# A change to a kernel

A Trainium2 kernel in Tile for eight cores. Each change is traced through the code before it is run; then its result is given, and at the end why.

## The inputs

From the reference program:

~~~python
D_MODEL = 1024
BATCH = 1
SEQ = 256
DEPTH = 2
CONV_WIDTH = 512
CONV_A_K = 3
N_HEADS = 8
HEAD_DIM = 64
ATTN_WIDTH = N_HEADS * HEAD_DIM
ROT_DIM = HEAD_DIM // 4
ROPE_THETA = 500000.0
MOBA_BLOCK = 256
MOBA_TOPK = 3
Q_CHUNK = 64
LRU_WIDTH = 512
LRU_BLOCKS = 8
LRU_BLOCK_DIM = LRU_WIDTH // LRU_BLOCKS
CONV_C_K = 4
LRU_C = 8.0
N_BRANCHES = 3
IN_COLS = 3 * CONV_WIDTH + 3 * ATTN_WIDTH + 2 * LRU_WIDTH + N_BRANCHES * D_MODEL
D_FF = 2816
N_EXPERTS = 8
TOP_K = 2
EXPERT_FF = 3584
EPS = 1e-6
NEG = -1e30
kernel_name = "hybrid_gated_conv_moba_rglru_moe"
_drawn_inputs = setup_float32
def setup_float32(seed: int = 0) -> dict:
    key = jax.random.key(0)
    ks = iter(jax.random.split(key, 32))
    L = DEPTH
    n_dense = (DEPTH + 1) // 2
    n_moe = DEPTH // 2
    def nrm(shape, fan_in):
        return jax.random.normal(next(ks), shape, jnp.float32) * (fan_in ** -0.5)
    def gain(shape):
        return 1.0 + 0.02 * jax.random.normal(next(ks), shape, jnp.float32)
    def bias(shape):
        return 0.02 * jax.random.normal(next(ks), shape, jnp.float32)
    a0 = jax.random.uniform(next(ks), (L, LRU_WIDTH), jnp.float32, 0.9, 0.999)
    return {
        "x": jax.random.normal(next(ks), (BATCH, SEQ, D_MODEL), jnp.float32),
        "norm_mix": gain((L, D_MODEL)),
        "w_in": nrm((L, D_MODEL, IN_COLS), D_MODEL),
        "conv_a_w": nrm((L, CONV_A_K, CONV_WIDTH), CONV_A_K),
        "wo_a": nrm((L, CONV_WIDTH, D_MODEL), CONV_WIDTH),
        "q_norm": gain((L, HEAD_DIM)),
        "k_norm": gain((L, HEAD_DIM)),
        "wo_b": nrm((L, ATTN_WIDTH, D_MODEL), ATTN_WIDTH),
        "conv_c_w": nrm((L, CONV_C_K, LRU_WIDTH), CONV_C_K),
        "conv_c_b": bias((L, LRU_WIDTH)),
        "rg_w_r": nrm((L, LRU_BLOCKS, LRU_BLOCK_DIM, LRU_BLOCK_DIM), LRU_BLOCK_DIM),
        "rg_b_r": bias((L, LRU_WIDTH)),
        "rg_w_i": nrm((L, LRU_BLOCKS, LRU_BLOCK_DIM, LRU_BLOCK_DIM), LRU_BLOCK_DIM),
        "rg_b_i": bias((L, LRU_WIDTH)),
        "rg_lambda": jnp.log(a0 / (1.0 - a0)),
        "wo_c": nrm((L, LRU_WIDTH, D_MODEL), LRU_WIDTH),
        "w_o": nrm((L, D_MODEL, D_MODEL), D_MODEL),
        "norm_ffn": gain((L, D_MODEL)),
        "ffn_w_gate": nrm((n_dense, D_MODEL, D_FF), D_MODEL),
        "ffn_w_up": nrm((n_dense, D_MODEL, D_FF), D_MODEL),
        "ffn_w_down": nrm((n_dense, D_FF, D_MODEL), D_FF),
        "moe_router": nrm((n_moe, D_MODEL, N_EXPERTS), D_MODEL),
        "moe_w_gate": nrm((n_moe, N_EXPERTS, D_MODEL, EXPERT_FF), D_MODEL),
        "moe_w_up": nrm((n_moe, N_EXPERTS, D_MODEL, EXPERT_FF), D_MODEL),
        "moe_w_down": nrm((n_moe, N_EXPERTS, EXPERT_FF, D_MODEL), EXPERT_FF),
    }
def setup_float32(seed=0):
    import zlib
    import numpy as np
    out = dict(_drawn_inputs(seed))
    spreads = {}
    factors = {'q_norm': 4.356, 'k_norm': 6.474, 'rg_b_r': 8.0, 'rg_b_i': 6.767}
    for name, (base, spread) in spreads.items():
        noise = np.random.default_rng([zlib.crc32(name.encode()), seed]).standard_normal(out[name].shape)
        drawn = base * np.exp(spread * noise) if base else spread * noise
        out[name] = __import__('jax').numpy.asarray(drawn.astype(out[name].dtype))
    for name, factor in factors.items():
        out[name] = (out[name] * factor).astype(out[name].dtype)
    return out
def setup_inputs():
    return {k: jnp.asarray(v).astype(jnp.bfloat16) for k, v in setup_float32(0).items()}
~~~

## The kernel

This version passes the check below.

~~~python
import numpy as np
import concourse.bass as bass
from concourse import mybir
from concourse.masks import make_identity, make_causal_mask
BF = mybir.dt.bfloat16
F16 = mybir.dt.float16
F32 = mybir.dt.float32
A = mybir.AluOpType
ACT = mybir.ActivationFunctionType
AX = mybir.AxisListType
C8 = ("core_a", "core_b", "hbm")
GROUPS = [list(range(8))]
def input_shard_spec():
    return {
        "conv_a_w": (None, None, C8),
        "conv_c_w": (None, None, C8),
        "conv_c_b": (None, C8),
        "rg_w_r": (None, C8, None, None),
        "rg_w_i": (None, C8, None, None),
        "rg_b_r": (None, C8),
        "rg_b_i": (None, C8),
        "rg_lambda": (None, C8),
        "wo_a": (None, None, C8),
        "wo_b": (None, None, C8),
        "wo_c": (None, None, C8),
        "w_o": (None, C8, None),
        "ffn_w_gate": (None, None, C8),
        "ffn_w_up": (None, None, C8),
        "ffn_w_down": (None, C8, None),
        "moe_w_gate": (None, C8, None, None),
        "moe_w_up": (None, C8, None, None),
        "moe_w_down": (None, C8, None, None),
    }
def rope_tables():
    inv = 500000.0 ** (-np.arange(0, 16, 2, dtype=np.float64) / 16)
    ang = (np.arange(256)[:, None] * inv[None, :]).T
    c, s = np.cos(ang), np.sin(ang)
    return np.stack([np.concatenate([c, c]), np.concatenate([s, -s])], axis=1).astype(np.float32)
def perm_blocks():
    t = np.zeros((128, 128), np.float16)
    for o in (0, 64):
        for j in range(8):
            t[o + 8 + j, o + j] = 1.0
            t[o + j, o + 8 + j] = 1.0
    return t
def kernel(tc, ins, outs):
    from contextlib import ExitStack
    with ExitStack() as es:
        _body(tc, ins, outs, es)
def _body(tc, ins, outs, es):
    nc = tc.nc
    V, S, G, T = nc.vector, nc.scalar, nc.gpsimd, nc.tensor
    const = es.enter_context(tc.sbuf_pool(name="const", bufs=1))
    sb = es.enter_context(tc.sbuf_pool(name="sb", bufs=1))
    sb2 = es.enter_context(tc.sbuf_pool(name="sb2", bufs=2))
    big = es.enter_context(tc.sbuf_pool(name="big", bufs=1))
    ps = es.enter_context(tc.psum_pool(name="ps", bufs=8))
    MO, WO, XO, XEND = 0, 81920, 114688, 143360
    YO, YEND = XEND, XEND + 30720
    xcur = [XO]
    def xt(shape, dt, name):
        n = 1
        for v in shape[1:]:
            n *= v
        n *= 4 if dt == F32 else 2
        n = (n + 31) // 32 * 32
        o = xcur[0]
        assert o + n <= XEND, (name, o + n)
        xcur[0] = o + n
        return big.tile(shape, dt, name=name, offset=o)
    def yt(shape, dt, name, off):
        n = 1
        for v in shape[1:]:
            n *= v
        n *= 4 if dt == F32 else 2
        assert YO + off + n <= YEND, name
        return big.tile(shape, dt, name=name, offset=YO + off)
    stream = []
    DEEP = 2.8
    def wdma(out, in_, us):
        i = nc.sync.dma_start(out=out, in_=in_)
        acc = 0.0
        for prev, pus in reversed(stream):
            if acc >= DEEP:
                tc.add_manual_dep(i.ins, prev.ins.name,
                                  mybir.DependencyInfo(mybir.DependencyClass.Sync, mybir.DependencyReason.DATA),
                                  reason="stream depth")
                break
            acc += pus
        stream.append((i, us))
        return i
    def bank(name, dt=F32, n=512, p=128):
        return ps.tile([128, 512 if dt == F32 else 1024], dt, name=name, tag="b")
    parm = const.tile([16, 128], BF, name="parm")
    nc.sync.dma_start(out=parm[:], in_=ins["norm_mix"].rearrange("l (k p) -> (l k) p", p=128))
    x = ins["x"][0]
    x_tok = [xt([128, 1024], BF, "x_tok%d" % i) for i in range(2)]
    for i in range(2):
        wdma(x_tok[i][:], x[128 * i:128 * i + 128, :], 0.8)
    pid = nc.sync.partition_id()
    w_in = ins["w_in"]
    wi, wo, wo2 = {}, {}, {}
    def load_win(l):
        wi[l] = [big.tile([128, 8, 2, 64], BF, name="wi%d" % j, offset=WO + 2048 * j) for j in range(7)]
        main = w_in[l, :, 0:4096].rearrange("(k p) (s r c) -> p k s r c", p=128, s=8, r=8)
        for j, s in enumerate((3, 4, 2, 6, 0, 7, 1, 5)):
            wdma(wi[l][j // 2][:, :, j % 2, :], main[:, :, s, bass.ds(pid, 1), :].rearrange("p k r c -> p k (r c)"), 0.73)
        gat = w_in[l, :, 4096:7168].rearrange("(k p) (b r c) -> p k b r c", p=128, b=3, r=8)
        for b in range(3):
            wdma(wi[l][4 + b][:].rearrange("p k a c -> p k (a c)"),
                 gat[:, :, b, bass.ds(pid, 1), :].rearrange("p k r c -> p k (r c)"), 1.46)
    def load_wo(l):
        wo[l] = sb.tile([128, 3, 4, 128], BF, name="wo")
        for b, n in ((0, "wo_a"), (2, "wo_c"), (1, "wo_b")):
            wdma(wo[l][:, b], ins[n][l].rearrange("(q j) n -> q j n", j=4), 0.4)
        wo2[l] = sb.tile([128, 1024], BF, name="wo2")
        wdma(wo2[l][:], ins["w_o"][l], 0.8)
    load_win(0)
    x_own = xt([32, 1024], BF, "x_own")
    nc.sync.dma_start(out=x_own[:], in_=x[bass.ds(pid * 32, 32), :])
    load_wo(0)
    identb = const.tile([128, 128], BF, name="identb")
    make_identity(nc, identb[:])
    identh = const.tile([128, 128], F16, name="identh")
    V.tensor_copy(identh[:], identb[:])
    identf = const.tile([128, 128], F32, name="identf")
    par = const.tile([48, 128], BF, name="par")
    V.memset(par[:], 0.0)
    G.dma_start(out=par[16:18, 0:64], in_=ins["q_norm"][:, :])
    G.dma_start(out=par[16:18, 64:128], in_=ins["k_norm"][:, :])
    G.dma_start(out=par[0:8, 64:128], in_=ins["conv_c_w"].rearrange("l k c -> (l k) c"))
    for l in range(2):
        G.dma_start(out=par[4 * l + 1:4 * l + 4, 0:64], in_=ins["conv_a_w"][l])
    for j, n in enumerate(("conv_c_b", "rg_b_r", "rg_b_i", "rg_lambda")):
        G.dma_start(out=par[8 + 2 * j:10 + 2 * j, 64:128], in_=ins[n][:, :])
    G.dma_start(out=par[32:48, :], in_=ins["norm_ffn"].rearrange("l (k p) -> (l k) p", p=128))
    rt = nc.inline_tensor(rope_tables(), name="rope_tab")
    rope = const.tile([128, 2, 256], F32, name="rope")
    G.memset(rope[:, 0, :], 1.0)
    G.memset(rope[:, 1, :], 0.0)
    for o in (0, 64):
        G.dma_start(out=rope[o:o + 16, :, :], in_=rt[:])
    pbt = nc.inline_tensor(perm_blocks(), name="perm_blk")
    perm = const.tile([128, 128], F16, name="perm")
    G.dma_start(out=perm[:], in_=pbt[:])
    rgw = const.tile([128, 2, 2, 64], BF, name="rgw")
    for j, n in enumerate(("rg_w_r", "rg_w_i")):
        G.dma_start(out=rgw[64:128, :, j, :], in_=ins[n][:, 0].rearrange("l i c -> i l c"))
    router = const.tile([128, 8, 8], BF, name="router")
    G.dma_start(out=router[:], in_=ins["moe_router"][0].rearrange("(k p) e -> p k e", p=128))
    pin = nc.inline_tensor(np.arange(8, dtype=np.float32)[:, None] * np.ones((1, 128), np.float32), name="pid_rows")
    pidv = const.tile([128, 1], F32, name="pidv")
    nc.sync.dma_start(out=pidv[:], in_=pin[bass.ds(pid, 1), :].rearrange("o p -> p o"))
    mask = const.tile([128, 128], BF, name="mask")
    make_causal_mask(nc, mask[:], -1e30)
    ones = const.tile([128, 128], BF, name="ones")
    V.memset(ones[:], 1.0)
    onesf = const.tile([128, 128], F32, name="onesf")
    G.memset(onesf[:], 1.0)
    blk2 = const.tile([128, 2], BF, name="blk2")
    V.memset(blk2[:], 0.0)
    V.memset(blk2[0:64, 0:1], 1.0)
    V.memset(blk2[64:128, 1:2], 1.0)
    tri = const.tile([128, 128], BF, name="tri")
    G.memset(tri[:], 1.0)
    G.affine_select(out=tri[:], in_=tri[:], compare_op=A.is_ge, fill=0.0, base=0, pattern=[[1, 128]], channel_multiplier=-1)
    iot = const.tile([128, 256], F16, name="iot")
    G.iota(iot[:], pattern=[[1, 256]], base=1, channel_multiplier=0, allow_small_or_imprecise_dtypes=True)
    zeros = const.tile([128, 512], BF, name="zeros")
    G.memset(zeros[:], 0.0)
    onehot = const.tile([128, 8], F32, name="onehot")
    V.tensor_scalar(onehot[:], iot[:, 0:8], -1.0, pidv[:, 0:1], A.add, A.is_equal)
    g32 = const.tile([128, 4, 8], F32, name="g32")
    pm = bank("pm", BF)
    T.transpose(pm[:, 0:16], parm[:], identb[0:16, 0:16])
    V.tensor_scalar(g32[:, 0:2, :].rearrange("p a b -> p (a b)"), pm[:, 0:16], 32.0, None, A.mult)
    kc = const.tile([128, 3], F32, name="kc")
    for j, v in enumerate((1024 * 1e-6, 64 * 1e-6, 0.0)):
        V.memset(kc[:, j:j + 1], v)
    def rsqrt(out, tmp, in_, j):
        S.activation(tmp, in_, ACT.Sqrt, bias=kc[:, j:j + 1])
        V.reciprocal(out, tmp)
    def exchange(dst, src, **kw):
        with tc.collective(replica_groups=GROUPS, shared_outs=[dst], sems=1) as cc:
            (recv,) = cc.sems
            inc = cc.remote_dma_broadcast_einops(dst, src, remote_sem=recv, **kw)
            cc.wait_inc(recv, inc, acquire=[dst])
    ss = sb.tile([128, 2], F32, name="ss")
    rs = sb.tile([128, 2], F32, name="rs")
    junk = xt([128, 1024], F32, "junk")
    hn = [xt([128, 1024], F16, "hn%d" % i) for i in range(2)]
    hT = sb.tile([128, 8, 8, 32], F16, name="hT")
    V.scalar_tensor_tensor(junk[:], x_tok[0][:], 1.0, x_tok[0][:], A.mult, A.mult, accum_out=ss[:, 0:1])
    S.activation(hn[1][:], x_tok[1][:], ACT.Square, accum_out=ss[:, 1:2])
    for i in range(2):
        rsqrt(rs[:, i:i + 1], ss[:, i:i + 1], ss[:, i:i + 1], 0)
        V.tensor_scalar(hn[i][:], x_tok[i][:], rs[:, i:i + 1], None, A.mult)
        tb = [bank("tb", F16) for _ in range(2)]
        for k in range(8):
            T.transpose(tb[k % 2][:, 128 * (k // 2):128 * (k // 2) + 128], hn[i][:, 128 * k:128 * k + 128], identh[:])
        for k in range(8):
            dst = hT[:, 4 * i:4 * i + 4, k, :]
            src = tb[k % 2][:, 128 * (k // 2):128 * (k // 2) + 128].rearrange("p (r t) -> p r t", r=4)
            if k % 2 == 0:
                V.tensor_scalar(dst, src, g32[:, 0, k:k + 1], None, A.mult)
            else:
                S.activation(dst, src, ACT.Copy, scale=g32[:, 0, k:k + 1])
    xb = bank("xb", BF)
    for k in range(8):
        T.transpose(xb[:, 32 * k:32 * k + 32], x_own[:, 128 * k:128 * k + 128], identb[0:32, 0:32])
    xT = const.tile([128, 8, 32], F32, name="xT")
    V.tensor_copy(xT[:].rearrange("p a b -> p (a b)"), xb[:, 0:256])
    V.tensor_copy(identf[:], identb[:])
    pp = bank("pp", BF)
    T.transpose(pp[:, 0:48], par[:], identb[0:48, 0:48])
    parT = const.tile([128, 48], F32, name="parT")
    V.tensor_copy(parT[:], pp[:, 0:48])
    qkgain = const.tile([128, 2], F32, name="qkgain")
    V.tensor_scalar(qkgain[:], parT[:, 16:18], 8.0, None, A.mult)
    V.tensor_scalar(g32[:, 2:4, :].rearrange("p a b -> p (a b)"), parT[:, 32:48], 32.0, None, A.mult)
    diag = const.tile([128, 2, 4, 128], BF, name="diag")
    for l in range(2):
        for k in range(4):
            G.tensor_scalar(diag[:, l, k, :], identb[:], parT[:, 4 * l + k:4 * l + k + 1], None, A.mult)
    H = slice(64, 128)
    hb = const.tile([128, 4], F32, name="hb")
    V.tensor_scalar(hb[H], parT[H, 10:14], 0.5, None, A.mult)
    cpos = const.tile([128, 2], F32, name="cpos")
    cneg = const.tile([128, 2], F32, name="cneg")
    lam = const.tile([128, 4, 2], F32, name="lam")
    V.tensor_copy(lam[H, 0, :], parT[H, 14:16])
    S.activation(lam[H, 1], lam[H, 0], ACT.Abs)
    S.activation(lam[H, 2], lam[H, 1], ACT.Exp, scale=-1.0)
    V.tensor_scalar(lam[H, 2], lam[H, 2], 1.0, None, A.add)
    S.activation(lam[H, 3], lam[H, 2], ACT.Ln)
    V.tensor_scalar(lam[H, 1], lam[H, 0], -1.0, 0.0, A.mult, A.max)
    V.tensor_tensor(lam[H, 3], lam[H, 3], lam[H, 1], A.add)
    V.tensor_scalar(cpos[H], lam[H, 3], 4.0, None, A.mult)
    V.tensor_scalar(cneg[H], lam[H, 3], -4.0, None, A.mult)
    def norm_T(gi, dt=F16):
        sq = sb.tile([128, 8, 32], BF, name="sq")
        S.activation(sq[:], xT[:], ACT.Square)
        xg = sb.tile([128, 8, 32], F32, name="xg")
        V.tensor_tensor(xg[:], xT[:], g32[:, gi, :].unsqueeze(2).broadcast_to([128, 8, 32]), A.mult)
        sp = bank("sp")
        for k in range(8):
            T.matmul(sp[:, 0:32], ones[:], sq[:, k, :], start=(k == 0), stop=(k == 7))
        rr = sb.tile([128, 32], F32, name="rr")
        rsqrt(rr[:], rr[:], sp[:, 0:32], 0)
        h = sb.tile([128, 8, 32], dt, name="h_own")
        V.tensor_tensor(h[:], xg[:], rr[:].unsqueeze(1).broadcast_to([128, 8, 32]), A.mult)
        return h
    def gather_h(h):
        hT = sb.tile([128, 8, 8, 32], F16, name="hT")
        exchange(hT[:].rearrange("p a b c -> p a (b c)"), h[:].rearrange("p b c -> p (b c)"), repeat="R p f -> S p R f")
        return hT
    def send_partials(pb, nb=4):
        n = 2 * nb
        snd = yt([128, 8, n, 32], F16, "snd%d" % n, 10240 if n == 8 else 26624)
        for i in range(nb):
            dst = snd[:, :, 2 * i:2 * i + 2, :]
            src = pb[i][:].rearrange("p (c s t) -> p s c t", c=2, s=8)
            if i % 2 == 0:
                V.tensor_copy(dst, src)
            else:
                S.copy(dst, src)
        rcv = yt([128, 8, 32 * n], F16, "rcv%d" % n, 14336 if n == 8 else 28672)
        exchange(rcv[:], snd[:].rearrange("p s c t -> p s (c t)"), rearrange="R p S f -> S p R f")
        return rcv
    def add_partials(rcv, c0=0, nb=4):
        n = 2 * nb
        rp = bank("rp")
        for r in range(8):
            T.matmul(rp[:, 0:32 * n], identh[:], rcv[:, r, :], start=(r == 0), stop=(r == 7))
        xf = xT[:, c0:c0 + n, :].rearrange("p a b -> p (a b)")
        V.tensor_tensor(xf, xf, rp[:, 0:32 * n], A.add)
    def mixer(l, hT):
        w = wi[l]
        xcur[0] = XO
        def proj(out, j):
            for k in range(8):
                T.matmul(out, w[j][:, k].rearrange("p a c -> p (a c)"), hT[:, :, k, :], start=(k == 0), stop=(k == 7))
        P2 = lambda n, dt=F32: xt([128, 256], dt, n)
        rg = xt([128, 2, 256], F32, "rg")
        for j in range(2):
            G.tensor_scalar(rg[:, j, :], rope[:, j, :], qkgain[:, l:l + 1], None, A.mult)
        U = xt([128, 260], F16, "U")
        G.memset(U[:, 0:3], 0.0)
        gate = xt([128, 3, 256], F16, "gate")
        b0, b1, b2, b3 = bank("b0"), bank("b1"), bank("b2"), bank("b3")
        proj(b0[:, 0:256], 0)
        proj(b1[:, 0:256], 1)
        proj(b2[:, 0:256], 2)
        aq, c1, s1 = P2("aq", BF), P2("c1", F16), P2("s1", F16)
        S.activation(aq[:], b0[:, 0:256], ACT.Square)
        V.tensor_tensor(c1[:], b0[:, 0:256], rg[:, 0, :], A.mult)
        V.tensor_tensor(s1[:], b0[:, 0:256], rg[:, 1, :], A.mult)
        rot = bank("rot")
        for i in range(2):
            T.matmul(rot[:, 256 + 2 * i:258 + 2 * i], aq[:, 128 * i:128 * i + 128], blk2[:], start=True, stop=True)
        rs4 = xt([128, 2, 2], F32, "rs4")
        S.activation(rs4[:].rearrange("p a b -> p (a b)"), rot[:, 256:260], ACT.Sqrt, bias=kc[:, 1:2])
        S.copy(U[64:128, 3:259], b1[64:128, 0:256])
        xa = xt([64, 256], F32, "xa")
        S.copy(xa[:], b2[0:64, 0:256])
        V.reciprocal(rs4[:], rs4[:])
        T.matmul(rot[:, 0:256], identh[:], c1[:], start=True, stop=False)
        T.matmul(rot[:, 0:256], perm[:], s1[:], start=False, stop=True)
        dg = xt([128, 2, 128], F32, "dg")
        for i in range(2):
            V.tensor_scalar(dg[:, i, :], identf[:], rs4[:, i, 1:2], None, A.mult)
        kb = bank("kb")
        T.matmul(kb[:, 0:256], onesf[:], dg[:].rearrange("p a b -> p (a b)"), start=True, stop=True)
        V.tensor_tensor(U[0:64, 3:259], b1[0:64, 0:256], xa[:], A.mult)
        kr = xt([64, 256], F32, "kr")
        S.copy(kr[:], rot[64:128, 0:256])
        qk = xt([64, 2, 256], F16, "qk")
        S.copy(qk[:, 0, :], rot[0:64, 0:256])
        V.tensor_tensor(qk[:, 1, :], kr[:], kb[0:64, 0:256], A.mult)
        rsq = xt([128, 2], F32, "rsq")
        V.tensor_scalar(rsq[:], rs4[:, :, 0], 0.125, None, A.mult)
        cvp = bank("cvp")
        for j in range(4):
            T.matmul(cvp[:, 0:256], diag[:, l, j, :], U[:, j:j + 256], start=(j == 0), stop=(j == 3))
        sc = [bank("sc0"), bank("sc1")]
        T.matmul(sc[0][:, 0:128], qk[:, 0, 0:128], qk[:, 1, 0:128], start=True, stop=False)
        T.matmul(sc[0][:, 0:128], identb[:], mask[:], start=False, stop=True)
        T.matmul(sc[1][:, 0:128], qk[:, 0, 128:256], qk[:, 1, 0:128], start=True, stop=True)
        T.matmul(sc[1][:, 128:256], qk[:, 0, 128:256], qk[:, 1, 128:256], start=True, stop=False)
        T.matmul(sc[1][:, 128:256], identb[:], mask[:], start=False, stop=True)
        proj(b3[:, 0:256], 3)
        xch = P2("xch", F16)
        S.activation(xch[H], cvp[H, 0:256], ACT.Identity, bias=parT[H, 8 + l:9 + l])
        ri = bank("ri")
        T.matmul(ri[H, 0:256], rgw[H, l, 0, :], xch[H], start=True, stop=True)
        T.matmul(ri[H, 256:512], rgw[H, l, 1, :], xch[H], start=True, stop=True)
        mx = xt([128, 2], F32, "mx")
        pe = xt([128, 384], F16, "pe")
        ph = xt([128, 384], F16, "ph")
        sm = xt([128, 2], F32, "sm")
        rng = [(0, 128), (128, 384)]
        for i in range(2):
            a, b = rng[i]
            V.tensor_reduce(mx[:, i:i + 1], sc[i][:, 0:b - a], AX.X, A.max)
            V.tensor_scalar(mx[:, i:i + 1], mx[:, i:i + 1], rsq[:, i:i + 1], -1.0, A.mult, A.mult)
            S.activation(pe[:, a:b], sc[i][:, 0:b - a], ACT.Exp, scale=rsq[:, i:i + 1], bias=mx[:, i:i + 1], accum_out=sm[:, i:i + 1])
            V.reciprocal(sm[:, i:i + 1], sm[:, i:i + 1])
            V.tensor_scalar(ph[:, a:b], pe[:, a:b], sm[:, i:i + 1], None, A.mult)
        tr, ti, aa, th = P2("tr"), P2("ti"), P2("aa"), P2("th")
        S.activation(tr[H], ri[H, 0:256], ACT.Tanh, scale=0.5, bias=hb[H, l:l + 1])
        S.activation(aa[H], tr[H], ACT.Exp, scale=cneg[H, l:l + 1], bias=cneg[H, l:l + 1])
        S.activation(th[H], tr[H], ACT.Tanh, scale=cpos[H, l:l + 1], bias=cpos[H, l:l + 1])
        S.activation(ti[H], ri[H, 256:512], ACT.Tanh, scale=0.5, bias=hb[H, 2 + l:3 + l])
        vT = P2("vT", F16)
        V.tensor_copy(vT[64:128], b3[64:128, 0:256])
        tv = bank("tv", F16)
        for i in range(2):
            T.transpose(tv[:, 64 * i:64 * i + 64], vT[64:128, 128 * i:128 * i + 128], identh[64:128, 64:128])
        vt = xt([128, 2, 64], F16, "vt")
        V.tensor_copy(vt[:].rearrange("p a b -> p (a b)"), tv[:, 0:128])
        ba = xt([64, 256], F32, "ba")
        S.copy(ba[:], b3[0:64, 0:256])
        ya = xt([64, 256], F16, "ya")
        V.tensor_tensor(ya[:], cvp[0:64, 0:256], ba[:], A.mult)
        tp = bank("tp", F16)
        for j in range(3):
            T.transpose(tp[:, 128 * j:128 * j + 128], ph[:, 128 * j:128 * j + 128], identh[:])
        pT = xt([128, 384], F16, "pT")
        V.tensor_copy(pT[:], tp[:, 0:384])
        ob = bank("ob")
        T.matmul(ob[0:64, 0:128], vt[:, 0, :], pT[:, 0:128], start=True, stop=True)
        T.matmul(ob[0:64, 128:256], vt[:, 0, :], pT[:, 128:256], start=True, stop=False)
        T.matmul(ob[0:64, 128:256], vt[:, 1, :], pT[:, 256:384], start=False, stop=True)
        yb = xt([64, 256], F16, "yb")
        V.tensor_copy(yb[:], ob[0:64, 0:256])
        gc, gi_, gt = P2("gc"), P2("gi"), P2("gt")
        S.copy(gc[H], b2[H, 0:256])
        S.activation(gt[H], b2[H, 0:256], ACT.Square)
        G.tensor_scalar(gt[H], gt[H], 0.044715, 1.0, A.mult, A.add)
        G.tensor_tensor(gi_[H], gt[H], gc[H], A.mult)
        S.activation(gt[H], gi_[H], ACT.Tanh, scale=0.7978845608028654)
        V.scalar_tensor_tensor(gt[H], gt[H], 1.0, gc[H], A.add, A.mult)
        gb = [bank("gb0"), bank("gb1")]
        for b in range(3):
            proj(gb[b // 2][:, 256 * (b % 2):256 * (b % 2) + 256], 4 + b)
        for b in range(3):
            o = gb[b // 2][:, 256 * (b % 2):256 * (b % 2) + 256]
            S.activation(gate[:, b, :], o, ACT.Tanh, scale=0.5)
        G.tensor_scalar(gate[:], gate[:], 0.5, 0.5, A.mult, A.add)
        a2 = P2("a2")
        G.tensor_tensor(a2[H], aa[H], aa[H], A.mult)
        V.scalar_tensor_tensor(th[H], a2[H], 1.0, th[H], A.add, A.mult)
        S.activation(th[H], th[H], ACT.Sqrt, scale=0.25)
        V.scalar_tensor_tensor(ti[H], ti[H], 1.0, xch[H], A.add, A.mult)
        V.tensor_tensor(th[H], th[H], ti[H], A.mult)
        hs = P2("hs")
        V.tensor_tensor_scan(hs[H], aa[H], th[H], 0.0, A.mult, A.add)
        yc = P2("yc", F16)
        V.scalar_tensor_tensor(yc[H], hs[H], 0.5, gt[H], A.mult, A.mult)
        acts = []
        m = yt([128, 256], F32, "m", 6144)
        mt = yt([128, 256], F32, "mt", 7168)
        mh = yt([128, 256], F16, "mh", 8192)
        for n, (b, src) in enumerate(((0, ya[:]), (2, yc[H]), (1, yb[:]))):
            at = yt([128, 4, 256], F16, "act%d" % b, 2048 * b)
            exchange(at[:], src, repeat="R (p j) f -> S (R p) j f", sizes={"p": 16})
            yp = bank("yp")
            for j in range(4):
                T.matmul(yp[:, 0:256], wo[l][:, b, j, :], at[:, j, :], start=(j == 0), stop=(j == 3))
            if n == 0:
                V.tensor_tensor(m[:], gate[:, b, :], yp[:, 0:256], A.mult)
            else:
                V.tensor_tensor(mt[:], gate[:, b, :], yp[:, 0:256], A.mult)
                V.tensor_tensor(mh[:] if n == 2 else m[:], m[:], mt[:], A.add)
        pb = [bank("pb%d" % i) for i in range(4)]
        for c in range(8):
            T.matmul(pb[c // 2][:, 256 * (c % 2):256 * (c % 2) + 256], wo2[l][:, 128 * c:128 * c + 128], mh[:], start=True, stop=True)
        add_partials(send_partials(pb))
    fg = big.tile([128, 8, 352], BF, name="fg", offset=WO + 14336)
    fu = big.tile([128, 8, 352], BF, name="fu", offset=WO + 19968)
    fd = big.tile([128, 3, 1024], BF, name="fd", offset=WO + 25600)
    wdma(fg[:], ins["ffn_w_gate"][0].rearrange("(k p) f -> p k f", p=128), 2.2)
    wdma(fu[:], ins["ffn_w_up"][0].rearrange("(k p) f -> p k f", p=128), 2.2)
    wdma(fd[:, 0:2, :], ins["ffn_w_down"][0, 0:256].rearrange("(k p) n -> p k n", p=128), 1.6)
    wdma(fd[0:96, 2, :], ins["ffn_w_down"][0, 256:352], 0.6)
    mixer(0, hT)
    load_win(1)
    mgw, muw, mdw = {}, {}, {}
    mg = ins["moe_w_gate"][0, 0].rearrange("(k p) f -> p k f", p=128)
    mu = ins["moe_w_up"][0, 0].rearrange("(k p) f -> p k f", p=128)
    md = ins["moe_w_down"][0, 0].rearrange("(k p) n -> p k n", p=128)
    def load_gu(c):
        o = MO + 8192 * c if c < 10 else WO + 8192 * (c - 10)
        mgw[c] = big.tile([128, 8, 256], BF, name="mg%d" % c, offset=o)
        muw[c] = big.tile([128, 8, 256], BF, name="mu%d" % c, offset=o + 4096)
        wdma(mgw[c][:], mg[:, :, 256 * c:256 * c + 256], 1.6)
        wdma(muw[c][:], mu[:, :, 256 * c:256 * c + 256], 1.6)
    def load_md(h):
        for q in range(7):
            mdw[h, q] = big.tile([128, 4, 512], BF, name="md%d_%d" % (h, q), offset=(XO, MO)[h] + 4096 * q)
            wdma(mdw[h, q][:], md[:, 4 * q:4 * q + 4, 512 * h:512 * h + 512], 1.6)
    for c in range(10):
        if c == 3:
            load_wo(1)
        load_gu(c)
    hT = gather_h(norm_T(2))
    act = yt([128, 3, 256], F16, "fact", 0)
    FT = [(0, 128), (128, 128), (256, 96)]
    for j, (f0, fn) in enumerate(FT):
        gu = bank("gu")
        for k in range(8):
            T.matmul(gu[0:fn, 0:256], fg[:, k, f0:f0 + fn], hT[:, :, k, :], start=(k == 0), stop=(k == 7))
        for k in range(8):
            T.matmul(gu[0:fn, 256:512], fu[:, k, f0:f0 + fn], hT[:, :, k, :], start=(k == 0), stop=(k == 7))
        tg = sb2.tile([128, 256], F32, name="tg")
        S.activation(tg[0:fn], gu[0:fn, 0:256], ACT.Silu)
        V.tensor_tensor(act[0:fn, j, :], tg[0:fn], gu[0:fn, 256:512], A.mult)
    pb = [bank("pd%d" % i) for i in range(4)]
    for c in range(8):
        for j, (f0, fn) in enumerate(FT):
            T.matmul(pb[c // 2][:, 256 * (c % 2):256 * (c % 2) + 256], fd[0:fn, j, 128 * c:128 * c + 128], act[0:fn, j, :],
                     start=(j == 0), stop=(j == 2))
    add_partials(send_partials(pb))
    hT = gather_h(norm_T(1))
    mixer(1, hT)
    h3 = norm_T(3)
    lg = bank("lg")
    for k in range(8):
        T.matmul(lg[0:32, 0:8], h3[:, k, :], router[:, k, :], start=(k == 0), stop=(k == 7))
    htp = bank("htp", F16)
    for k in range(8):
        T.transpose(htp[0:32, 128 * k:128 * k + 128], h3[:, k, :], identh[:])
    top = sb.tile([32, 8], F32, name="top")
    wt = sb.tile([32, 4], F32, name="wt")
    eq = sb.tile([32, 8], F32, name="eq")
    comb = sb.tile([32, 8], F32, name="comb")
    hown = yt([32, 1032], F16, "hown", 0)
    V.max(top[:], lg[0:32, 0:8])
    V.tensor_tensor(wt[:, 0:1], top[:, 0:1], top[:, 1:2], A.subtract)
    S.activation(wt[:, 1:2], wt[:, 0:1], ACT.Tanh, scale=0.5)
    V.tensor_copy(hown[:, 0:512], htp[0:32, 0:512])
    S.copy(hown[:, 512:1024], htp[0:32, 512:1024])
    V.tensor_scalar(wt[:, 2:3], wt[:, 1:2], 0.5, 0.5, A.mult, A.add)
    V.tensor_scalar(wt[:, 3:4], wt[:, 1:2], -0.5, 0.5, A.mult, A.add)
    V.scalar_tensor_tensor(wt[:, 3:4], wt[:, 0:1], 0.0, wt[:, 3:4], A.is_gt, A.mult)
    V.tensor_scalar(eq[:], lg[0:32, 0:8], top[:, 0:1], wt[:, 2:3], A.is_equal, A.mult)
    V.tensor_scalar(comb[:], lg[0:32, 0:8], top[:, 1:2], wt[:, 3:4], A.is_equal, A.mult)
    V.tensor_tensor(hown[:, 1024:1032], comb[:], eq[:], A.add)
    hall = yt([128, 2, 1032], F16, "hall", 14336)
    exchange(hall[:], hown[:], repeat="R (p j) f -> S (R p) j f", sizes={"p": 16})
    gus = [bank("gus%d" % i) for i in range(4)]
    for g in gus:
        T.matmul(g[:], zeros[:, 0:128], zeros[:], start=True, stop=True)
    for c in range(10, 14):
        load_gu(c)
    load_md(0)
    own = sb.tile([128, 2], F32, name="own")
    eqo = sb.tile([128, 2, 8], F32, name="eqo")
    V.tensor_tensor(eqo[:], hall[:, :, 1024:1032], onehot[:].unsqueeze(1).broadcast_to([128, 2, 8]), A.mult)
    V.tensor_reduce(own[:], eqo[:], AX.X, A.add)
    msk = sb.tile([128, 2], BF, name="msk")
    V.tensor_scalar(msk[:], own[:], 0.0, None, A.is_gt)
    pc = bank("pc")
    T.matmul(pc[:, 0:1], tri[:], msk[:, 0:1], start=True, stop=True)
    T.matmul(pc[:, 1:2], tri[:], msk[:, 1:2], start=True, stop=False)
    T.matmul(pc[:, 1:2], ones[:], msk[:, 0:1], start=False, stop=True)
    T.matmul(pc[:, 2:3], ones[:], msk[:, 0:1], start=True, stop=False)
    T.matmul(pc[:, 2:3], ones[:], msk[:, 1:2], start=False, stop=True)
    cnt = sb.tile([128, 1], mybir.dt.int32, name="cnt")
    V.tensor_scalar(cnt[:], pc[:, 2:3], 1.0, None, A.max)
    pos = sb.tile([128, 2], F32, name="pos")
    V.tensor_tensor(pos[:], pc[:, 0:2], msk[:], A.mult)
    sel = sb.tile([128, 2, 256], BF, name="sel")
    selw = sb.tile([128, 2, 256], F16, name="selw")
    for i in range(2):
        V.tensor_scalar(sel[:, i, :], iot[:], pos[:, i:i + 1], None, A.is_equal)
        V.tensor_scalar(selw[:, i, :], iot[:], pos[:, i:i + 1], own[:, i:i + 1], A.is_equal, A.mult)
    n_reg = T.value_load(cnt[0:1, 0:1], min_val=1, max_val=256)
    sreg = T.shape_register(0)
    T.move_shape([sreg], [[(1, n_reg)]])
    hg = yt([128, 8, 256], BF, "hg", 22528)
    for k in range(8):
        for j in range(2):
            T.matmul(gus[k // 2][:, 256 * (k % 2):256 * (k % 2) + 256].shape_from_register(sreg), hall[:, j, 128 * k:128 * k + 128],
                     sel[:, j, :].shape_from_register(sreg), start=(j == 0), stop=(j == 1))
        if k % 2 == 1:
            dst = hg[:, k - 1:k + 1, :].rearrange("p a b -> p (a b)")
            if k % 4 == 1:
                V.tensor_copy(dst, gus[k // 2][:])
            else:
                S.copy(dst, gus[k // 2][:])
    swt = sb.tile([128, 2, 256], F16, name="swt")
    sw = bank("sw", F16)
    for a in range(2):
        for i in range(2):
            T.transpose(sw[:, 256 * a + 128 * i:256 * a + 128 * i + 128], selw[:, i, 128 * a:128 * a + 128], identh[:])
    for a in range(2):
        V.tensor_copy(swt[:, a, :].rearrange("p (q j) -> p j q", j=2), sw[:, 256 * a:256 * a + 256].rearrange("p (j q) -> p j q", j=2))
    mact = yt([128, 28, 256], BF, "mact", 0)
    for f in range(28):
        c, o = f // 2, 128 * (f % 2)
        gu = gus[f % 4]
        for w_, z in ((mgw[c], 0), (muw[c], 256)):
            for k in range(8):
                T.matmul(gu[:, z:z + 256].shape_from_register(sreg), w_[:, k, o:o + 128], hg[:, k, :].shape_from_register(sreg),
                         start=(k == 0), stop=(k == 7))
        tg = sb2.tile([128, 256], F32, name="tgm")
        S.activation(tg[:], gu[:, 0:256], ACT.Silu)
        V.tensor_tensor(mact[:, f, :], tg[:], gu[:, 256:512], A.mult)
    load_md(1)
    xo = sb.tile([128, 8, 32], BF, name="xo")
    def down(h):
        acc = [bank("acc%d" % i) for i in range(2)]
        for a_ in acc:
            T.matmul(a_[:], zeros[:, 0:128], zeros[:], start=True, stop=True)
        for f in range(28):
            for d in range(4):
                T.matmul(acc[d // 2][:, 256 * (d % 2):256 * (d % 2) + 256].shape_from_register(sreg),
                         mdw[h, f // 4][:, f % 4, 128 * d:128 * d + 128], mact[:, f, :].shape_from_register(sreg),
                         start=(f == 0 and d % 2 == 0), stop=(f == 27), skip_group_check=True)
        return acc
    def scatter(h, acc):
        ot = yt([128, 4, 256], F16, "ot", 18432)
        for i in range(2):
            dst = ot[:, 2 * i:2 * i + 2, :].rearrange("p a b -> p (a b)")
            if i == 0:
                V.tensor_copy(dst, acc[i][:])
            else:
                S.copy(dst, acc[i][:])
        os_ = yt([128, 2, 512], F16, "os_", 20480)
        for a in range(2):
            to = bank("to", F16)
            for d in range(4):
                T.transpose(to[:, 128 * d:128 * d + 128], ot[:, d, 128 * a:128 * a + 128], identh[:])
            if a == 0:
                V.tensor_copy(os_[:, a, :], to[:, 0:512])
            else:
                S.copy(os_[:, a, :], to[:, 0:512])
        pb = [bank("pf%d" % i) for i in range(2)]
        for d in range(4):
            for a in range(2):
                T.matmul(pb[d // 2][:, 256 * (d % 2):256 * (d % 2) + 256], os_[:, a, 128 * d:128 * d + 128], swt[:, a, :],
                         start=(a == 0), stop=(a == 1))
        return send_partials(pb, nb=2)
    def output(h, rcv):
        add_partials(rcv, c0=4 * h, nb=2)
        V.tensor_copy(xo[:, 4 * h:4 * h + 4, :], xT[:, 4 * h:4 * h + 4, :])
        fo = bank("fo", BF)
        for q in range(2):
            for c in range(2):
                T.transpose(fo[32 * q:32 * q + 32, 128 * c:128 * c + 128], xo[:, 4 * h + 2 * q + c, :], identb[:])
        fs = sb.tile([64, 256], BF, name="fs%d" % h)
        V.tensor_copy(fs[:], fo[0:64, 0:256])
        fall = yt([64, 8, 256], BF, "fall%d" % h, (14336, 22528)[h])
        exchange(fall[:], fs[:], repeat="R p f -> S p R f")
        for q in range(2):
            nc.sync.dma_start(
                out=outs[0][0][:, 512 * h + 256 * q:512 * h + 256 * q + 256].rearrange("(r t) d -> t r d", t=32),
                in_=fall[32 * q:32 * q + 32])
    r0 = scatter(0, down(0))
    a1 = down(1)
    output(0, r0)
    r1 = scatter(1, a1)
    output(1, r1)
~~~

## The check

Each version is built for the chip and then run in the instruction-level simulator with its race detector on. The run must end, and the outputs must be finite and agree with the reference within bounds. A version can fail by a data race, a semaphore race, a deadlock, NaN or inf, wrong values, a read of memory that it has not written, or a refusal by the build. The simulator fills memory that was never written with NaN and refuses most reads of bytes that still belong to an earlier tile. Tile gives a tile its slot at its first write; tiles of one tag take their slots in the order in which the code first writes them, while other ready work may be reordered; a deadlock over slots is found when the kernel is built. The race detector takes semaphore waits and drains, with what follows from them, as order. Queue order serves between TensorE's matmuls and transposes, except in the row-tile case below; on another engine it does not order a compute instruction's write after an earlier compute instruction's read, whatever the distance. It also counts as data races, when nothing orders them, two engines on one PSUM bank and 32-partition quadrant, reads included; two matmuls from different row tiles of one tiling mode into one bank and quadrant; and two Pool instructions in which different Q7 cores both read or both write the same 16 partitions, the cores being counted from each operand's start partition. A wait on an engine's compute instruction covers its earlier compute instructions. Most reads of SBUF or PSUM bytes last written under another tensor's name are refused, padding included.

## Change 1, to the kernel above

~~~diff
--- before.py
+++ after.py
@@ -1,3 +1,4 @@
+from contextlib import ExitStack
 import numpy as np
 import concourse.bass as bass
 from concourse import mybir
@@ -44,7 +45,6 @@
             t[o + j, o + 8 + j] = 1.0
     return t
 def kernel(tc, ins, outs):
-    from contextlib import ExitStack
     with ExitStack() as es:
         _body(tc, ins, outs, es)
 def _body(tc, ins, outs, es):
@@ -157,7 +157,7 @@
     V.memset(ones[:], 1.0)
     onesf = const.tile([128, 128], F32, name="onesf")
     G.memset(onesf[:], 1.0)
-    blk2 = const.tile([128, 2], BF, name="blk2")
+    blk2 = const.tile([128, 2], F32, name="blk2")
     V.memset(blk2[:], 0.0)
     V.memset(blk2[0:64, 0:1], 1.0)
     V.memset(blk2[64:128, 1:2], 1.0)
@@ -180,11 +180,18 @@
     def rsqrt(out, tmp, in_, j):
         S.activation(tmp, in_, ACT.Sqrt, bias=kc[:, j:j + 1])
         V.reciprocal(out, tmp)
+    cur = {}
+    def open_block(bufs):
+        st = ExitStack()
+        cur["cc"] = st.enter_context(tc.collective(replica_groups=GROUPS, shared_outs=[b[:] for b in bufs], sems=len(bufs)))
+        cur["st"] = st
+        cur["slots"] = list(cur["cc"].sems)
+    def close_block():
+        cur["st"].close()
     def exchange(dst, src, **kw):
-        with tc.collective(replica_groups=GROUPS, shared_outs=[dst], sems=1) as cc:
-            (recv,) = cc.sems
-            inc = cc.remote_dma_broadcast_einops(dst, src, remote_sem=recv, **kw)
-            cc.wait_inc(recv, inc, acquire=[dst])
+        cc, recv = cur["cc"], cur["slots"].pop(0)
+        inc = cc.remote_dma_broadcast_einops(dst, src, remote_sem=recv, **kw)
+        cc.wait_inc(recv, inc, acquire=[dst])
     ss = sb.tile([128, 2], F32, name="ss")
     rs = sb.tile([128, 2], F32, name="rs")
     junk = xt([128, 1024], F32, "junk")
@@ -250,13 +257,12 @@
         h = sb.tile([128, 8, 32], dt, name="h_own")
         V.tensor_tensor(h[:], xg[:], rr[:].unsqueeze(1).broadcast_to([128, 8, 32]), A.mult)
         return h
-    def gather_h(h):
-        hT = sb.tile([128, 8, 8, 32], F16, name="hT")
+    def gather_h(h, hT):
         exchange(hT[:].rearrange("p a b c -> p a (b c)"), h[:].rearrange("p b c -> p (b c)"), repeat="R p f -> S p R f")
         return hT
-    def send_partials(pb, nb=4):
+    def send_partials(pb, rcv, nb=4):
         n = 2 * nb
-        snd = yt([128, 8, n, 32], F16, "snd%d" % n, 10240 if n == 8 else 26624)
+        snd = yt([128, 8, n, 32], F16, "snd%d" % n, 8704 if n == 8 else 14336)
         for i in range(nb):
             dst = snd[:, :, 2 * i:2 * i + 2, :]
             src = pb[i][:].rearrange("p (c s t) -> p s c t", c=2, s=8)
@@ -264,7 +270,6 @@
                 V.tensor_copy(dst, src)
             else:
                 S.copy(dst, src)
-        rcv = yt([128, 8, 32 * n], F16, "rcv%d" % n, 14336 if n == 8 else 28672)
         exchange(rcv[:], snd[:].rearrange("p s c t -> p s (c t)"), rearrange="R p S f -> S p R f")
         return rcv
     def add_partials(rcv, c0=0, nb=4):
@@ -291,7 +296,7 @@
         proj(b0[:, 0:256], 0)
         proj(b1[:, 0:256], 1)
         proj(b2[:, 0:256], 2)
-        aq, c1, s1 = P2("aq", BF), P2("c1", F16), P2("s1", F16)
+        aq, c1, s1 = P2("aq"), P2("c1", F16), P2("s1", F16)
         S.activation(aq[:], b0[:, 0:256], ACT.Square)
         V.tensor_tensor(c1[:], b0[:, 0:256], rg[:, 0, :], A.mult)
         V.tensor_tensor(s1[:], b0[:, 0:256], rg[:, 1, :], A.mult)
@@ -397,12 +402,11 @@
         V.tensor_tensor_scan(hs[H], aa[H], th[H], 0.0, A.mult, A.add)
         yc = P2("yc", F16)
         V.scalar_tensor_tensor(yc[H], hs[H], 0.5, gt[H], A.mult, A.mult)
-        acts = []
         m = yt([128, 256], F32, "m", 6144)
         mt = yt([128, 256], F32, "mt", 7168)
         mh = yt([128, 256], F16, "mh", 8192)
         for n, (b, src) in enumerate(((0, ya[:]), (2, yc[H]), (1, yb[:]))):
-            at = yt([128, 4, 256], F16, "act%d" % b, 2048 * b)
+            at = acts[b]
             exchange(at[:], src, repeat="R (p j) f -> S (R p) j f", sizes={"p": 16})
             yp = bank("yp")
             for j in range(4):
@@ -415,7 +419,7 @@
         pb = [bank("pb%d" % i) for i in range(4)]
         for c in range(8):
             T.matmul(pb[c // 2][:, 256 * (c % 2):256 * (c % 2) + 256], wo2[l][:, 128 * c:128 * c + 128], mh[:], start=True, stop=True)
-        add_partials(send_partials(pb))
+        add_partials(send_partials(pb, rcv8[0]))
     fg = big.tile([128, 8, 352], BF, name="fg", offset=WO + 14336)
     fu = big.tile([128, 8, 352], BF, name="fu", offset=WO + 19968)
     fd = big.tile([128, 3, 1024], BF, name="fd", offset=WO + 25600)
@@ -423,6 +427,11 @@
     wdma(fu[:], ins["ffn_w_up"][0].rearrange("(k p) f -> p k f", p=128), 2.2)
     wdma(fd[:, 0:2, :], ins["ffn_w_down"][0, 0:256].rearrange("(k p) n -> p k n", p=128), 1.6)
     wdma(fd[0:96, 2, :], ins["ffn_w_down"][0, 256:352], 0.6)
+    acts = [yt([128, 4, 256], F16, "act%d" % b, 2048 * b) for b in range(3)]
+    rcv8 = [yt([128, 8, 256], F16, "rcv8_%d" % i, 14336 + 4096 * i) for i in range(2)]
+    hT2 = sb.tile([128, 8, 8, 32], F16, name="hT2")
+    hT1 = sb.tile([128, 8, 8, 32], F16, name="hT")
+    open_block(acts + [rcv8[0], hT2, rcv8[1], hT1])
     mixer(0, hT)
     load_win(1)
     mgw, muw, mdw = {}, {}, {}
@@ -443,7 +452,7 @@
         if c == 3:
             load_wo(1)
         load_gu(c)
-    hT = gather_h(norm_T(2))
+    hT = gather_h(norm_T(2), hT2)
     act = yt([128, 3, 256], F16, "fact", 0)
     FT = [(0, 128), (128, 128), (256, 96)]
     for j, (f0, fn) in enumerate(FT):
@@ -460,8 +469,11 @@
         for j, (f0, fn) in enumerate(FT):
             T.matmul(pb[c // 2][:, 256 * (c % 2):256 * (c % 2) + 256], fd[0:fn, j, 128 * c:128 * c + 128], act[0:fn, j, :],
                      start=(j == 0), stop=(j == 2))
-    add_partials(send_partials(pb))
-    hT = gather_h(norm_T(1))
+    add_partials(send_partials(pb, rcv8[1]))
+    hall = yt([128, 2, 1032], F16, "hall", 18432)
+    hT = gather_h(norm_T(1), hT1)
+    close_block()
+    open_block(acts + [rcv8[0], hall])
     mixer(1, hT)
     h3 = norm_T(3)
     lg = bank("lg")
@@ -486,8 +498,8 @@
     V.tensor_scalar(eq[:], lg[0:32, 0:8], top[:, 0:1], wt[:, 2:3], A.is_equal, A.mult)
     V.tensor_scalar(comb[:], lg[0:32, 0:8], top[:, 1:2], wt[:, 3:4], A.is_equal, A.mult)
     V.tensor_tensor(hown[:, 1024:1032], comb[:], eq[:], A.add)
-    hall = yt([128, 2, 1032], F16, "hall", 14336)
     exchange(hall[:], hown[:], repeat="R (p j) f -> S (R p) j f", sizes={"p": 16})
+    close_block()
     gus = [bank("gus%d" % i) for i in range(4)]
     for g in gus:
         T.matmul(g[:], zeros[:, 0:128], zeros[:], start=True, stop=True)
@@ -518,7 +530,7 @@
     n_reg = T.value_load(cnt[0:1, 0:1], min_val=1, max_val=256)
     sreg = T.shape_register(0)
     T.move_shape([sreg], [[(1, n_reg)]])
-    hg = yt([128, 8, 256], BF, "hg", 22528)
+    hg = yt([128, 8, 256], BF, "hg", 22560)
     for k in range(8):
         for j in range(2):
             T.matmul(gus[k // 2][:, 256 * (k % 2):256 * (k % 2) + 256].shape_from_register(sreg), hall[:, j, 128 * k:128 * k + 128],
@@ -560,14 +572,14 @@
                          start=(f == 0 and d % 2 == 0), stop=(f == 27), skip_group_check=True)
         return acc
     def scatter(h, acc):
-        ot = yt([128, 4, 256], F16, "ot", 18432)
+        ot = yt([128, 4, 256], F16, "ot", 20480)
         for i in range(2):
             dst = ot[:, 2 * i:2 * i + 2, :].rearrange("p a b -> p (a b)")
             if i == 0:
                 V.tensor_copy(dst, acc[i][:])
             else:
                 S.copy(dst, acc[i][:])
-        os_ = yt([128, 2, 512], F16, "os_", 20480)
+        os_ = yt([128, 2, 512], F16, "os_", 22528)
         for a in range(2):
             to = bank("to", F16)
             for d in range(4):
@@ -581,7 +593,7 @@
             for a in range(2):
                 T.matmul(pb[d // 2][:, 256 * (d % 2):256 * (d % 2) + 256], os_[:, a, 128 * d:128 * d + 128], swt[:, a, :],
                          start=(a == 0), stop=(a == 1))
-        return send_partials(pb, nb=2)
+        return send_partials(pb, rcv4[h], nb=2)
     def output(h, rcv):
         add_partials(rcv, c0=4 * h, nb=2)
         V.tensor_copy(xo[:, 4 * h:4 * h + 4, :], xT[:, 4 * h:4 * h + 4, :])
@@ -591,14 +603,17 @@
                 T.transpose(fo[32 * q:32 * q + 32, 128 * c:128 * c + 128], xo[:, 4 * h + 2 * q + c, :], identb[:])
         fs = sb.tile([64, 256], BF, name="fs%d" % h)
         V.tensor_copy(fs[:], fo[0:64, 0:256])
-        fall = yt([64, 8, 256], BF, "fall%d" % h, (14336, 22528)[h])
-        exchange(fall[:], fs[:], repeat="R p f -> S p R f")
+        exchange(fall[h][:], fs[:], repeat="R p f -> S p R f")
         for q in range(2):
             nc.sync.dma_start(
                 out=outs[0][0][:, 512 * h + 256 * q:512 * h + 256 * q + 256].rearrange("(r t) d -> t r d", t=32),
-                in_=fall[32 * q:32 * q + 32])
+                in_=fall[h][32 * q:32 * q + 32])
+    rcv4 = [yt([128, 8, 128], F16, "rcv4_%d" % i, 16384 + 2048 * i) for i in range(2)]
+    fall = [yt([64, 8, 256], BF, "fall0", 24576), sb.tile([64, 8, 256], BF, name="fall1")]
+    open_block([rcv4[0], fall[0], rcv4[1], fall[1]])
     r0 = scatter(0, down(0))
     a1 = down(1)
     output(0, r0)
     r1 = scatter(1, a1)
     output(1, r1)
+    close_block()
~~~

### Trace

1. Hunks in order.
- `ExitStack` import moves to module level.
- `blk2` and `aq` become F32 (the `rot[:, 256:260]` matmuls).
- `exchange` takes semaphores from a long-lived collective held in `cur`. `open_block` and `close_block` are new.
- `gather_h` and `send_partials` take their destinations. `snd8` moves to 8704 and `snd4` to 14336.
- `mixer` uses the shared tiles `acts[b]` and `rcv8[0]`.
- Before `mixer(0)`: `acts`, `rcv8`, `hT2`, `hT1`, and a block of seven semaphores.
- After the dense FFN: `hall` is made at 18432, block 1 closes, and block 2 opens with five. It closes after the `hall` exchange.
- `hg` moves to 22560, `ot` to 20480, `os_` to 22528.
- `rcv4` sits at 16384 and 18432, `fall0` at 24576, `fall1` in `sb`, under block 3 with four semaphores.

2. Names. `mixer` reads `acts` and `rcv8`, assigned before its first call. `scatter` and `output` read `rcv4` and `fall`, assigned before `scatter(0, down(0))`. Both functions are closures in `_body`, so the lookup happens at call time. `kernel` finds `ExitStack` at module level. Closed.

3. The F32 norm matmul. Stationary `aq[:, 128*i:128*i+128]` is F32 [128,128], moving `blk2` is F32 [128,2], and the output is four F32 columns of bank `rot`. The later `rot[:, 0:256]` group starts with `start=True` and clears the bank's bits, as the Trainium skill says, but not the data. The four columns were finished by their own `stop=True` and are not accumulated again. `kb` already multiplies F32 by F32 through `onesf` and `dg`. Legal, and no less exact.

4. XO space. Through `rs4`: 2048+544+1536+1024+512+512+32 = 6208. `xa`, `dg`, `kr`, `qk` bring it to 10304. `rsq`, `xch`, `mx`, `pe`, `ph`, `sm` bring it to 12448. `tr` to `th` give 16544; `vT`, `vt`, `ba`, `ya`, `pT`, `yb` give 20128. `gc`, `gi`, `gt`, `a2`, `hs`, `yc` give 25760, below 28672. Closed.

5. Total SBUF. `sb` gains `hT2` and `fall1`, 4096 each.
- const: 4352 through `rgw`, 5536 through `onesf`, 7360 through `zeros`, 8576 through `xT`, 10848 through `diag`, 10976 in all.
- sb: 16384 before, 24576 now. sb2: 4096.
- If `big` reached YEND = 174080, the sum would be 213728, above the usable space of about 212,800 by about 900.
- The highest printed tile is now `fall0`, ending at 143360+28672 = 172032; the old `rcv4` that ended at 30720 is gone.
- With that extent the sum is 211680, leaving about 1,200 bytes.
The SBUF page of the Trainium skill gives about 208 KiB usable, so it fits if the extent follows the tiles. Tight, not a clear failure.

6. Semaphore counts. Block 1 pops three for `acts`, one for `rcv8[0]`, one for `hT2`, one for `rcv8[1]`, one for `hT1`: seven. Block 2 pops 3+1+1 = 5. Block 3 pops `rcv4[0]`, `fall[0]`, `rcv4[1]`, `fall[1]`: 4. Within a block each semaphore receives one broadcast and one `wait_inc`, so no two transfers of a block share a count. Closed against a semaphore race. The builder's treatment of a destination declared as `b[:]` and acquired as a rearranged view is not printed.

7. Does `hT1`, with name and tag "hT" in a one-buffer pool, block the first collective? The earlier `hT` is read by `proj` for `w[0]` to `w[6]` in `mixer(0)`. None of these reads depends on an exchange: gates, `ya`, `yc` and `yb` are all computed before or beside the sends. A ready signal that needs the slot waits for the seven projections and then goes out. It is late, but makes no cycle. `hT2` has its own tag. Closed.

8. YO layout, with half-open byte ranges. `acts` [0,6144), `m`/`mt`/`mh` to 8704, `snd8` [8704,12800), `rcv8_0` [14336,18432), `rcv8_1` [18432,22528). These are disjoint within block 1. `fact` is still `yt([128, 3, 256], F16, "fact", 0)`: bytes [0,1536), inside `acts[0]` at [0,2048).

9. Formerly each call of `mixer` made a new `act0`. The first `act0` ended its life with the first `yp` matmuls, and `fact` could follow it. Now one tile `acts[0]` is written by the first exchange of `mixer(0)` and again by the first exchange of `mixer(1)`, and is named in the `shared_outs` of block 2. Tile's release of a tile depends on all its accessors, so `acts[0]` is released only after the `yp` matmuls of `mixer(1)`.

10. Does `fact` need that release? Its first write is `V.tensor_tensor(act[0:fn, j, :], ...)`, between the two mixers, and it claims bytes that the live `acts[0]` holds. Waiting chain: `fact` waits for `acts[0]` to be released. That release waits for `mixer(1)`. `mixer(1)` reads the `hT` returned by `gather_h(norm_T(1), hT1)`, whose `xT` comes from `add_partials(send_partials(pb, rcv8[1]))`. That `pb` comes from matmuls that read `fact`. The chain closes into a cycle, independent of timing.

11. Could the overlap instead be ordered by addresses alone, as write after read? Then `fact` would follow the first reads of `acts[0]`, block 2's entry would follow the reads of `fact`, and the second exchange would rewrite `acts[0]` before its reads. That would be clean. How an explicit `offset` is placed over a live tile is not printed. The stated rule that a tile takes its slot at its first write and is released after all accessors favours the cycle.

12. Other overlaps. `rcv8[0]` also spans both mixers, but nothing lands in [14336,18432) between them. `hall` [18432,22560) follows the last read of `rcv8_1`. `hown` [0,2064) follows `mixer(1)`, and `mact` [0,14336) comes later still. `hg` [22560,26656) begins at `hall`'s end.

13. Block 3. `snd4` [14336,16384), `rcv4` [16384,20480), `ot` to 22528, `os_` to 24576, `fall0` to 28672: disjoint. `rcv4_1` and `ot` replace `hall` after the gather matmuls, `os_` replaces the ends of `hall` and `hg`, and `fall0` replaces `hg` after the gate/up matmuls. None of those reads depends on block 3. Closed.

14. Weighing. The first fault is the life of `acts[0]` stretched over `fact`, a slot cycle on every schedule and found at build. The space margin of step 5 is a second, weaker risk. If offset tiles are ordered only by address, nothing else found fails. The forecast is a deadlock, `fact` waiting for `acts[0]`.

Verdict before the run: it deadlocks (chance of passing: 36 in 100).

### Result

The version deadlocked.

~~~text
concourse.bass_interp.DeadlockException: Deadlock detected!
Tile mu10_1074 (needed by I-1076, InstDMACopy from kernel.py::81) is waiting for a slot of tag 'offset=86016 bytes=4096 bufs=1 align_bytes=32' of pool 'big' (bufs=1); live tiles on the bytes of that tag's free slots: wi2_559, wi3_560.
Tile mg10_1073 (needed by I-1075, InstDMACopy from kernel.py::81) is waiting for a slot of tag 'offset=81920 bytes=4096 bufs=1 align_bytes=32' of pool 'big' (bufs=1); live tiles on the bytes of that tag's free slots: wi0_557, wi1_558.
Tile mg11_1077 (needed by I-1079, InstDMACopy from kernel.py::81) is waiting for a slot of tag 'offset=90112 bytes=4096 bufs=1 align_bytes=32' of pool 'big' (bufs=1); live tiles on the bytes of that tag's free slots: wi4_561, wi5_562.
Tile fact_641 (needed by I-661, InstTensorTensor from kernel.py::466) is waiting for a slot of tag 'offset=143360 bytes=1536 bufs=1 align_bytes=32' of pool 'big' (bufs=1); live tiles on the bytes of that tag's free slots: act0_306.
Tile tg_699 (needed by I-700, InstActivation from kernel.py::465) is waiting for a slot of tag 'tg' (without tag= or offset=, a tile's tag is its name) of pool 'sb2' (bufs=2); all of that tag's slots are held by tg_659, tg_679.
If the tiles on a line above must be live at the same time, raise bufs= for their tag or give some of them another tag.
If tiles on the same bytes must be live at the same time, give one of them other bytes, for example with offset= or a larger ring window.
Core 0, ins I-701, InstTensorTensor from kernel.py::466 deadlocked waiting for instruction I-700, InstActivation from kernel.py::465 to complete in instruction I-701
Core 0, ins I-706, InstMatmult from kernel.py::470 deadlocked waiting for instruction I-661, InstTensorTensor from kernel.py::466 to complete in instruction I-706
Core 0, ins I-707, InstMatmult from kernel.py::470 deadlocked waiting for instruction I-681, InstTensorTensor from kernel.py::466 to complete in instruction I-707
[cut]
~~~

## Trying a fix

Steps 8 to 10 found it: `fact_641`, tag offset 143360 (`YO`), 1536 bytes, needed by I-661, waits for `act0_306`, live until `mixer(1)`. `fact` needs bytes outside the shared tiles; [12800,14336) is exactly free. `hown` also lies on `acts`, inside open block 2, so it moves too.

~~~diff
--- before.py
+++ after.py
@@ -454,5 +454,5 @@
         load_gu(c)
     hT = gather_h(norm_T(2), hT2)
-    act = yt([128, 3, 256], F16, "fact", 0)
+    act = yt([128, 3, 256], F16, "fact", 12800)
     FT = [(0, 128), (128, 128), (256, 96)]
     for j, (f0, fn) in enumerate(FT):
@@ -487,5 +487,5 @@
     eq = sb.tile([32, 8], F32, name="eq")
     comb = sb.tile([32, 8], F32, name="comb")
-    hown = yt([32, 1032], F16, "hown", 0)
+    hown = yt([32, 1032], F16, "hown", 22560)
     V.max(top[:], lg[0:32, 0:8])
     V.tensor_tensor(wt[:, 0:1], top[:, 0:1], top[:, 1:2], A.subtract)
~~~

`fact` fills the gap between `snd8`, which ends at 12800, and `rcv8_0` at 14336, so it no longer waits for `acts[0]`. `hown` ends at 24624 and only `hg` follows it there, after the exchange. The space extent stays 28672. The first fault may have hidden one in blocks 2 or 3, or in the second use of `snd8` or `h_own` within block 1. Passing is more likely than not. Chance of passing: 72 in 100.

The patched version passed the check.

The pass confirms that the cycle through `fact` is gone; the patched version was not run on a chip. The patch cures the fault for the check and keeps the whole change. It puts the first write of `hg` behind the send of `hown`. No run tested the `hown` move alone, so its need is not proven. The forecast's "only `hg` follows it there" is false: `os_` [22528,24576) and `fall0` [24576,28672) also cover bytes of `hown`.

## Why change 1 failed

The rule that decides is Tile's: of overlapping tiles placed by offset, the first writes keep program order, and each waits for the last use of the tiles written earlier on its bytes. The message shows that wait. Before the change, `at = yt(...)` inside `mixer` made a new `act0` at each call, so the first one ended with the `yp` matmuls of `mixer(0)` and `fact` could take its bytes.

On a chip. The build stops while the instructions are being ordered, so no program exists and nothing reaches a chip.

The trace in hindsight. The forecast was right. Step 10 decided it, with step 9 supplying the lifetime.

Step 13 is false in a detail: "`os_` replaces the ends of `hall` and `hg`". `os_` [22528,24576) covers the last 32 bytes of `hall` and the first 2016 of `hg`, whose end at 26656 lies under `fall0`.

The result settles step 11: explicit offsets do wait for live tiles. Step 5's space doubt, 211680 of about 212,800 bytes, is settled by the patched version, whose tile sizes and highest extent are the same.

Step 12 left `hown` at "follows `mixer(1)`" without asking whether block 2, still open, holds `acts`; the patched version moves `hown` away, so no run answers that. Step 6's unprinted acquire handling passed in the patched version.

To carry over. When per-call tiles at explicit offsets are hoisted into one tile reused by two calls, list every tile first written between the calls. Its bytes must miss the hoisted tile's range if any use of that tile, up to its last, depends on it, directly or through other work; otherwise it only waits for that last use.
